# A change to a kernel

A Trainium2 kernel in Tile. Each change is traced through the code before it is run; then its result is given, and at the end why.

## The inputs

From the reference program:

~~~python
D_MODEL = 1024
BATCH = 1
SEQ = 1024
DEPTH = 2
CHUNK = 64
D_MIX = D_MODEL
D_RET = D_MIX // 2
D_SB = D_MIX - D_RET
RET_HEADS = 4
RET_HEAD_DIM = D_RET // RET_HEADS
SB_HEADS = 8
SB_HEAD_DIM = D_SB // SB_HEADS
Q_BLOCK = 128
ROPE_BASE = 10000.0
EPS = 1e-6
ADA_SCALE = 0.2
SPLIT_SIZES = [D_RET] * 4 + [D_SB] * 4
D_IN = sum(SPLIT_SIZES)
kernel_name = "hybrid_retention_stickbreaking_block"
_drawn_inputs = setup_inputs
def setup_inputs(seed: int = 0) -> dict:
    key = jax.random.key(seed)
    ks = jax.random.split(key, 8)
    f32 = jnp.float32
    x = jax.random.normal(ks[0], (BATCH, SEQ, D_MODEL), f32)
    c = jax.random.normal(ks[1], (BATCH, D_MODEL), f32)
    norm_g = 1.0 + 0.02 * jax.random.normal(ks[2], (DEPTH, D_MODEL), f32)
    w_ada = jax.random.normal(ks[3], (DEPTH, D_MODEL, 3 * D_MODEL), f32) * (ADA_SCALE * D_MODEL ** -0.5)
    b_ada = 0.02 * jax.random.normal(ks[4], (DEPTH, 3 * D_MODEL), f32)
    w_in = jax.random.normal(ks[5], (DEPTH, D_MODEL, D_IN), f32) * (D_MODEL ** -0.5)
    w_out = jax.random.normal(ks[6], (DEPTH, D_MIX, D_MODEL), f32) * (D_MIX ** -0.5)
    final_g = 1.0 + 0.02 * jax.random.normal(ks[7], (D_MODEL,), f32)
    return {"x": x, "c": c, "norm_g": norm_g, "w_ada": w_ada, "b_ada": b_ada,
            "w_in": w_in, "w_out": w_out, "final_g": final_g}
def setup_inputs(seed=0):
    import zlib
    import numpy as np
    out = dict(_drawn_inputs(seed))
    spreads = {}
    factors = {'norm_g': 8.0, 'b_ada': 3.616, 'final_g': 2.861}
    for name, (base, spread) in spreads.items():
        noise = np.random.default_rng([zlib.crc32(name.encode()), seed]).standard_normal(out[name].shape)
        drawn = base * np.exp(spread * noise) if base else spread * noise
        out[name] = __import__('jax').numpy.asarray(drawn.astype(out[name].dtype))
    for name, factor in factors.items():
        out[name] = (out[name] * factor).astype(out[name].dtype)
    return out
~~~

## The kernel

This version passes the check below.

~~~python
import math
from contextlib import ExitStack
import numpy as np
import concourse.bass as bass
import concourse.tile as tile
from concourse import mybir
from concourse._compat import with_exitstack
from concourse.masks import make_identity
F16 = mybir.dt.float16
BF16 = mybir.dt.bfloat16
F32 = mybir.dt.float32
AF = mybir.ActivationFunctionType
ALU = mybir.AluOpType
PSUM = bass.MemoryType.PSUM
DRAM = bass.MemoryType.DRAM
P = 128
S = 1024
D = 1024
DEPTH = 2
NK = D // P
NT = S // P
CH = 512
EPS = 1e-6
WS = 256.0
HS = 1.0
DS = 1.0 / (WS * HS)
AS = 256.0
def retention_constants():
    f = np.float32
    lg = np.log1p(-(f(2.0) ** (f(-5.0) - np.arange(4, dtype=f)))).astype(f)
    i = np.arange(P, dtype=f)
    m, c = i[:, None], i[None, :]
    same = (i[:, None] // 64) == (i[None, :] // 64)
    later = (c // 64) > (m // 64)
    scale = f(P ** -0.5)
    mask = np.zeros((P, 4, P), f)
    qdec = np.exp((i[:, None] + f(1.0)) * lg[None, :]).astype(np.float64)
    for h in range(4):
        dec = np.exp((np.abs(c - m) - (c + 1)).astype(np.float64) * lg[h])
        mask[:, h] = np.where(same | later, dec * np.exp((m - 127.0) * lg[h]), 0.0)
    kdec = (np.exp((f(127.0) - i)[:, None] * lg[None, :]) * scale).astype(f)
    bdec = [float(np.exp(f(P) * lg[h])) for h in range(4)]
    cols = np.concatenate([kdec * f(DS), EPS / qdec ** 2], 1).astype(f)
    return mask, cols, bdec
def rotary_constants():
    f = np.float32
    inv = (f(10000.0) ** (-np.arange(64, dtype=f) / f(64))).astype(f)
    ang = (np.arange(S, dtype=f)[:, None] * inv[None, :]).astype(f)
    cs = np.stack([np.cos(ang.astype(np.float64)), np.sin(ang.astype(np.float64))]) * DS
    return np.ascontiguousarray(
        cs.astype(f).reshape(2, NT, P, 64).transpose(2, 1, 0, 3)
    )
def diagonal_mask():
    i = np.arange(P)
    return np.where(i[None, :] < i[:, None], 0.0, -1e30).astype(np.float32)
MASK, COLS, BDEC = retention_constants()
class Engine:
    def __init__(self, flow, kind, real):
        self.flow, self.kind, self.real = flow, kind, real
    def __getattr__(self, name):
        real = getattr(self.real, name)
        def run(*args, **kw):
            ins_ = real(*args, **kw)
            outs = [kw.get("out", args[0] if args else None)]
            ins = [a for a in (*args[0 if "out" in kw else 1:], *(v for k, v in kw.items() if k != "out"))
                   if isinstance(a, bass.AP)]
            outs += [kw["accum_out"]] if "accum_out" in kw else []
            self.flow.note(self.kind, name, outs, ins)
            self.flow.log.append((ins_, self.kind, self.flow.st_, self.flow.clock[self.kind], outs[0].tensor.name))
        return run
class Flow:
    def __init__(self):
        self.clock = dict(pe=0.0, act=0.0, dve=0.0, pool=0.0, dma=0.0)
        self.streams = []
        self.done = {}
        self.ready = {}
        self.used = {}
        self.rings = {}
        self.big = set()
        self.bank = {}
        self.log = []
        self.end = 0.0
        self.n = 0
    def ring(self, tile, tag, bufs):
        r = self.rings.setdefault(tag, [])
        if len(r) >= bufs:
            self.used[tile.tensor.name] = self.used.get(r[-bufs], 0.0)
        r.append(tile.tensor.name)
        return tile
    def price(self, kind, name, outs, ins):
        n = outs[0].free_size()
        if kind == "pe":
            passes = 4 if ins[0].dtype == F32 else 1
            if name == "transpose":
                return 109 if passes == 4 else 64
            return max(n / 2.4, 30) * passes * (0.6 if outs[0].shape[0] == 64 else 1) + 2
        if kind == "act":
            scales = sum(1 for a in ins[1:] if a.free_size() == 1)
            return n / 1.2 + (51 if ins[0].space == PSUM else 93) + 93 * scales
        if kind == "dve":
            n = max([n] + [a.free_size() for a in ins])
            return (n + 65) / 0.96
        if kind == "pool":
            return (464 if name == "tensor_tensor" else 156) if n == 1 else 93 + 2.53 * n
        return outs[0].free_nbytes() * 128 / 360 + 50
    def part(self, a):
        name = a.tensor.name
        return (name, a.offset) if name in self.big else name
    def note(self, kind, name, outs, ins):
        t = self.clock[kind]
        for a in ins:
            t = max(t, self.ready.get(self.part(a), 0.0))
        for a in outs:
            t = max(t, self.used.get(a.tensor.name, 0.0))
        for a in (*ins, *outs):
            if a.space == PSUM:
                t = max([t] + [e + 60 for k, e in self.bank.get(a.tensor.name, {}).items() if k != kind])
        if kind == "dma":
            t = max(t, self.clock["pe"])
        e = t + self.price(kind, name, outs, ins)
        self.clock[kind] = e
        self.st_ = t
        for a in (*ins, *outs):
            if a.space == PSUM:
                self.bank.setdefault(a.tensor.name, {})[kind] = e
            if a.tensor.name not in self.big:
                self.used[a.tensor.name] = max(self.used.get(a.tensor.name, 0.0), e)
        e += 1900 if kind == "dma" else 60
        for a in outs:
            self.ready[self.part(a)] = max(self.ready.get(self.part(a), 0.0), e)
        self.end = e
    def mark(self, key):
        self.done[key] = self.end
    def spawn(self, rank, gen, needs=(), room=None, eng=None):
        self.n += 1
        self.streams.append([rank, self.n, gen, needs, room, eng, self.clock["pe"]])
    def at(self, s):
        rank, n, gen, needs, room, eng, t = s
        if room is not None and not room():
            return None
        for k in needs:
            if isinstance(k, bass.AP):
                t = max(t, self.ready[self.part(k)])
            elif k in self.done:
                t = max(t, self.done[k])
            else:
                return None
        if eng is not None:
            t = max(t, self.clock[eng] - 300)
        return t
    def run(self):
        while self.streams:
            can = [(t, s) for t, s in ((self.at(s), s) for s in self.streams) if t is not None]
            if not can:
                raise RuntimeError("no stream can go on: " + "; ".join(
                    f"{s[2].__name__} {[k for k in s[3] if isinstance(k, tuple)]}" for s in self.streams))
            ready = [s for t, s in can if t <= self.clock["pe"]]
            if ready:
                s = min(ready, key=lambda s: s[:2])
            else:
                t, s = min(can, key=lambda c: (c[0], c[1][0], c[1][1]))
                for m_ in self.streams:
                    if m_[0] == MAIN:
                        why = str([k[:2] if isinstance(k, tuple) else k.tensor.name for k in m_[3] if (self.done.get(k, 1e12) if isinstance(k, tuple) else self.ready[self.part(k)]) > self.clock["pe"]]) + (" room" if m_[4] is not None and not m_[4]() else "") + getattr(m_[2].gi_yieldfrom, "__name__", "")
                        self.why = getattr(self, "why", {}); self.why[why] = self.why.get(why, 0) + t - self.clock["pe"]
                self.clock["pe"] = t
            try:
                r = next(s[2])
            except StopIteration:
                self.streams.remove(s)
                continue
            r = r if isinstance(r, tuple) else (r,)
            s[3:6] = (*r, *((), None, None)[len(r):])
class Room:
    def __init__(self, n):
        self.n = n
    def has(self, n=1):
        return lambda: self.n >= n
DRAIN, FEED, RETAIN, NORM, ATTEND, ADAPT, MAIN = range(7)
@with_exitstack
def trunk(ctx: ExitStack, tc, x, c, norm_g, w_ada, b_ada, w_in, w_out, final_g,
          rot, rmask, rcols, dmask, out):
    nc = tc.nc
    flow = Flow()
    pe, act, dve, pool, sp = (Engine(flow, k, e) for k, e in (
        ("pe", nc.tensor), ("act", nc.scalar), ("dve", nc.vector), ("pool", nc.gpsimd), ("dma", nc.sync)))
    const = ctx.enter_context(tc.tile_pool(name="const", bufs=1))
    big = ctx.enter_context(tc.tile_pool(name="big", bufs=1))
    wk = ctx.enter_context(tc.tile_pool(name="wk", bufs=2))
    ps = ctx.enter_context(tc.tile_pool(name="ps", bufs=2, space=PSUM))
    dram = ctx.enter_context(tc.tile_pool(name="dram", bufs=1, space=DRAM))
    ctx.enter_context(tc.manual_schedule())
    N4 = 6
    room4, roomq, roomv, rooms = Room(N4), Room(2), Room(2), Room(2)
    roomr, roomw, rooma = Room(2), Room(2), Room(1)
    roomat, roomst, roomt, roomrot = Room(4), Room(3), Room(4), Room(2)
    def f4(name):
        return flow.ring(wk.tile([P, 1024], F32, tag="f4", bufs=N4, name=name), "f4", N4)
    def f2(name, tag="f2", bufs=4):
        return flow.ring(wk.tile([P, 512], F32, tag=tag, bufs=bufs, name=name), tag, bufs)
    def bank(name, tag="g", bufs=5):
        return flow.ring(ps.tile([P, 512], F32, tag=tag, bufs=bufs, name=name), tag, bufs)
    def apart(tile):
        flow.big.add(tile.tensor.name)
        return tile
    ident = const.tile([P, P], F32, name="ident")
    make_identity(nc, ident)
    identb = const.tile([P, P], BF16, name="identb")
    dve.tensor_copy(identb, ident)
    ones = const.tile([P, P], F32, name="ones")
    pool.memset(ones, 1.0)
    nhalf = const.tile([P, 1], F32, name="nhalf")
    pool.memset(nhalf, -0.5)
    x_v = x.rearrange("o (b p) d -> (o b) p d", p=P)
    out_v = out.rearrange("o (b p) d -> (o b) p d", p=P)
    x1 = dram.tile([NT, P, D], F32, name="x1")
    x2 = dram.tile([NT, P, D], F32, name="x2")
    c_sb = const.tile([P, NK], F32, name="c_sb")
    sp.dma_start(out=c_sb, in_=c.rearrange("o (p k) -> (o p) k", k=NK))
    rows = const.tile([64, P], F32, name="rows")
    sp.dma_start(out=rows[0:48], in_=b_ada.rearrange("l (r q) -> (l r) q", q=P))
    sp.dma_start(out=rows[48:64], in_=norm_g.rearrange("l (r q) -> (l r) q", q=P))
    c_act = const.tile([P, NK], F32, name="c_act")
    act.activation(c_act, c_sb, AF.Sigmoid)
    dve.tensor_mul(c_act, c_act, c_sb)
    bg = const.tile([P, 64], F32, name="bg")
    bgp = bank("bgp")
    pe.transpose(bgp[:, :64], rows, ident[:64, :64])
    dve.tensor_copy(bg, bgp[:, :64])
    rcols_sb = const.tile([P, 8], F32, name="rcols_sb")
    dmask_sb = const.tile([P, P], BF16, name="dmask_sb")
    def load_constants():
        d32 = f2("d32")
        sp.dma_start(out=d32[:, :P], in_=dmask)
        dve.tensor_copy(dmask_sb, d32[:, :P])
        sp.dma_start(out=rcols_sb, in_=rcols)
    shs = [const.tile([P, NK], F32, name=f"sh{l}") for l in range(DEPTH)]
    s1s = [const.tile([P, NK], F32, name=f"s1{l}") for l in range(DEPTH)]
    gates = {}
    def staged(srcs, use, ahead=2):
        sts = []
        for k in range(len(srcs)):
            while len(sts) < min(k + ahead + 1, len(srcs)):
                if len(sts) > k and not roomst.n:
                    break
                yield (), roomst.has()
                roomst.n -= 1
                st = f2("wst", "wst", 3)
                src = srcs[len(sts)]
                dst = st if len(src.shape) == 2 else st.rearrange("p (s q) -> p s q", s=4)
                sp.dma_start(out=dst, in_=src)
                sts.append(st)
            yield [sts[k]], None, "dve"
            yield from use(k, sts[k])
            roomst.n += 1
    def ada_half(l, third, hf):
        acc = f2("acc", "ada", 1)
        src = w_ada[l].rearrange("(p k) f -> p k f", k=NK)
        f0 = third * D + hf * 512
        def use(k, st):
            if k == 0:
                dve.tensor_scalar(acc, st, c_act[:, 0:1], None, op0=ALU.mult)
            else:
                dve.scalar_tensor_tensor(out=acc, in0=st, scalar=c_act[:, k:k + 1], in1=acc,
                                         op0=ALU.mult, op1=ALU.add)
            yield ()
        yield from staged([src[:, k, f0:f0 + 512] for k in range(NK)], use)
        yield [acc]
        return acc
    def modulation(l):
        for third, m in ((1, s1s[l]), (0, shs[l])):
            for hf in range(2):
                acc = yield from ada_half(l, third, hf)
                pt = bank("pm")
                for k in range(4):
                    pe.matmul(pt[:, k:k + 1], acc[:, k * P:(k + 1) * P], ones[:, 0:1],
                              start=True, stop=True)
                c0 = l * 24 + third * 8 + hf * 4
                dve.tensor_add(m[:, hf * 4:hf * 4 + 4], pt[:, :4], bg[:, c0:c0 + 4])
            if third == 1:
                dve.tensor_scalar(m, m, 1.0, HS, op0=ALU.add, op1=ALU.mult)
                dve.tensor_mul(m, m, bg[:, 48 + l * 8:48 + l * 8 + 8])
            else:
                dve.tensor_scalar(m, m, HS, None, op0=ALU.mult)
        flow.mark(("mod", l))
    def gate_rows(l):
        gate = wk.tile([P, D], F32, tag="gate", bufs=1, name="gate")
        sp.dma_start(out=gate, in_=b_ada[l:l + 1, 2 * D:3 * D].broadcast_to([P, D]))
        for hf in range(2):
            acc = yield from ada_half(l, 2, hf)
            pt = bank("pg")
            pe.matmul(pt, ones, acc, start=True, stop=True)
            gs = gate[:, hf * 512:(hf + 1) * 512]
            dve.tensor_add(gs, pt, gs)
        gates[l] = gate
        flow.mark(("gate", l))
    def adapt(l):
        yield from gate_rows(l)
        if l + 1 < DEPTH:
            yield from modulation(l + 1)
    def rstd_of(xt, junk):
        ss = wk.tile([P, 1], F32, tag="ss", bufs=4, name="ss")
        act.activation(junk, xt, AF.Square, accum_out=ss)
        ms = wk.tile([P, 1], F32, tag="ms", bufs=4, name="ms")
        pool.tensor_scalar(ms, ss, 1.0 / D, EPS, op0=ALU.mult, op1=ALU.add)
        r = wk.tile([P, 1], F32, tag="rs", bufs=4, name="rs")
        pool.tensor_tensor(out=r, in0=ms, in1=nhalf[:, 0:1], op=ALU.pow)
        return r
    def normalised(xt):
        xn = f4("xn")
        r = rstd_of(xt, xn)
        yield [r]
        act.mul(xn, xt, r[:, 0:1])
        return xn
    H = {}
    def h_chunk(l, ch, xns):
        if ch == 0:
            H[l] = (apart(big.tile([P, NK, S], F16, tag="hh", name="hh")),
                    apart(big.tile([P, NK, S], F16, tag="hl", name="hl")))
        hh, hl = H[l]
        for k in range(NK):
            yield xns, roomt.has(), "dve"
            roomt.n -= 1
            pt = bank("pht")
            for j in range(4):
                pe.transpose(pt[:, j * P:(j + 1) * P], xns[j][:, k * P:(k + 1) * P], ident)
            h32 = f2("h32")
            dve.tensor_scalar(h32, pt, s1s[l][:, k:k + 1], shs[l][:, k:k + 1],
                              op0=ALU.mult, op1=ALU.add)
            sl = slice(ch * CH, (ch + 1) * CH)
            flow.spawn(DRAIN, h_parts(l, ch, k, sl, h32), [h32])
        room4.n += 4
    def h_parts(l, ch, k, sl, h32):
        hh, hl = H[l]
        act.copy(hh[:, k, sl], h32)
        yield [hh[:, k, sl]]
        dve.tensor_sub(hl[:, k, sl], h32, hh[:, k, sl])
        flow.mark(("h", l, ch, k))
        roomt.n += 1
    W = {}
    def feed():
        for g, pieces in groups:
            yield (), roomw.has()
            roomw.n -= 1
            wh = apart(wk.tile([P, NK, 512], F16, tag="wh", bufs=2, name="wh"))
            wl = apart(wk.tile([P, NK, 512], F16, tag="wl", bufs=2, name="wl"))
            W[g] = (wh, wl)
            def use(k, st):
                act.mul(wh[:, k], st, WS)
                yield [wh[:, k]], None, "dve"
                dve.scalar_tensor_tensor(out=wl[:, k], in0=st, scalar=WS, in1=wh[:, k],
                                         op0=ALU.mult, op1=ALU.subtract)
                flow.mark(("w", g, k))
            yield from staged([pieces(k) for k in range(NK)], use)
    def in_pieces(l, first, off):
        src = w_in[l].rearrange("(k p) (s q) -> k p s q", p=P, s=8)
        return lambda k: src[k][:, first:first + 4, off:off + P]
    def out_pieces(l, hf):
        src = w_out[l].rearrange("(k p) f -> k p f", p=P)
        return lambda k: src[k][:, hf * 512:(hf + 1) * 512]
    groups = []
    for l in range(DEPTH):
        for i in range(4):
            groups.append((("P", l, i), in_pieces(l, 4, i * P)))
            groups.append((("R", l, i), in_pieces(l, 0, i * P)))
        for hf in range(2):
            groups.append((("O", l, hf), out_pieces(l, hf)))
    def three(acc, ah, al, bh, bl, keys):
        for k in range(NK):
            yield keys(k)
            pe.matmul(acc, ah(k), bh(k), start=(k == 0), stop=False)
            pe.matmul(acc, ah(k), bl(k), start=False, stop=False)
            pe.matmul(acc, al(k), bh(k), start=False, stop=(k == NK - 1))
    Y = {}
    Q = {}
    def stick_project(l, p):
        hh, hl = H[l]
        g = ("P", l, p)
        yield [("w", g, 0)], lambda: roomq.n >= 1 and roomv.n
        roomq.n -= 1
        roomv.n -= 1
        wh, wl = W[g]
        q2 = [apart(wk.tile([P, S], F16, tag="q2", bufs=4, name=f"q2{j}")) for j in range(2)]
        k2 = [apart(wk.tile([P, 2, S], F16, tag="k2", bufs=4, name=f"k2{j}")) for j in range(2)]
        vh = [apart(wk.tile([P, 4, P], F16, tag="vh", bufs=4, name=f"vh{j}")) for j in range(2)]
        vl = [apart(wk.tile([P, 4, P], F16, tag="vl", bufs=4, name=f"vl{j}")) for j in range(2)]
        sgs = [None, None]
        Q[l, p] = q2, k2, vh, vl, sgs
        def project(col, ch):
            acc = bank("acc", "pj", 2)
            cs = slice(col * P, (col + 1) * P)
            ts = slice(ch * CH, (ch + 1) * CH)
            yield from three(acc, lambda k: wh[:, k, cs], lambda k: wl[:, k, cs],
                             lambda k: hh[:, k, ts], lambda k: hl[:, k, ts],
                             lambda k: [("w", g, k), ("h", l, ch, k)])
            return acc
        def queries(col, ch, acc):
            ts = slice(ch * CH, (ch + 1) * CH)
            fl = wk.tile([P, 2, CH], F16, tag="fl", bufs=1, name="fl")
            act.mul(fl[:, 0], acc, DS)
            yield [fl]
            dve.scalar_tensor_tensor(out=fl[:, 1], in0=acc, scalar=DS, in1=fl[:, 0],
                                     op0=ALU.mult, op1=ALU.subtract)
            yield [fl]
            for j in range(2):
                rows_j = slice(64 * j, 64 * j + 64)
                for up in range(2):
                    rows_u = slice(64 * up, 64 * up + 64)
                    if col == 0:
                        sp.dma_start(out=q2[j][rows_u, ts], in_=fl[rows_j, up])
                    else:
                        sp.dma_start(out=k2[j][rows_u, :, ts], in_=fl[rows_j])
            flow.mark(("qk"[col], l, p, ch))
        def values(ch, acc):
            v32 = f2("v32", "v32", 2)
            act.mul(v32, acc, DS)
            yield [v32]
            pt = bank("pvt")
            for j in range(4):
                pe.transpose(pt[:, j * P:(j + 1) * P], v32[:, j * P:(j + 1) * P], ident)
            pv = pt.rearrange("p (j e) -> p j e", j=4)
            yield [pt]
            act.copy(vh[ch], pv)
            yield [vh[ch]]
            dve.tensor_sub(vl[ch], pv, vh[ch])
            flow.mark(("v", l, p, ch))
        def gates_of(ch, acc):
            yield (), roomt.has()
            roomt.n -= 1
            sig = f2("sig")
            act.activation(sig, acc, AF.Sigmoid, scale=DS)
            sg = wk.tile([P, CH], F32, tag="sgs", bufs=2, name="sg")
            yield [sig]
            dve.scalar_tensor_tensor(out=sg, in0=acc, scalar=DS, in1=sig, op0=ALU.mult, op1=ALU.mult)
            sgs[ch] = sg
            roomt.n += 1
            flow.mark(("sg", l, p, ch))
        for ch in range(2):
            for col in range(3):
                acc = yield from project(col, ch)
                flow.spawn(DRAIN, values(ch, acc) if col == 2 else queries(col, ch, acc), [acc])
            if ch == 0:
                flow.spawn(ATTEND, attend(l, p))
        for ch in range(2):
            acc = yield from project(3, ch)
            yield (), rooms.has()
            rooms.n -= 1
            flow.spawn(DRAIN, gates_of(ch, acc), [acc])
        roomw.n += 1
    def attend(l, p):
        yield (), rooma.has()
        rooma.n -= 1
        at = {}
        for b in range(NT):
            for j in range(2):
                ch = b // 4
                need = [(o, l, p, i) for i in range(ch + 1) for o in "qk"]
                yield need, room4.has(2)
                room4.n -= 2
                flow.spawn(ATTEND, head_block(l, p, b, j, at))
            if b == 0:
                flow.spawn(ATTEND, weigh(l, p, at))
    def head_block(l, p, b, j, at):
        q2, k2 = Q[l, p][:2]
        n = (b + 1) * P
        beta = f4("beta")
        keep = f4("keep")
        for s0 in range(0, n, 512):
            w = min(512, n - s0)
            z = bank("z")
            qb = q2[j][:, b * P:(b + 1) * P]
            pe.matmul(z[:, :w], qb, k2[j][:, 0, s0:s0 + w], start=True, stop=False)
            if s0 + w == n:
                pe.matmul(z[:, w - P:w], identb, dmask_sb, start=False, stop=False)
            pe.matmul(z[:, :w], qb, k2[j][:, 1, s0:s0 + w], start=False, stop=True)
            yield [z]
            act.activation(keep[:, s0:s0 + w], z[:, :w], AF.Sigmoid, scale=-0.125)
            act.activation(beta[:, s0:s0 + w], z[:, :w], AF.Sigmoid, scale=0.125)
            if s0 + w < n:
                yield (), None, "act"
        if b == NT - 1:
            roomq.n += 0.5
        yield [keep], None, "dve"
        kr = keep[:, :n][:, ::-1]
        dve.tensor_tensor_scan(out=kr, data0=kr, data1=kr, initial=1.0,
                               op0=ALU.mult, op1=ALU.bypass)
        yield [keep, beta], None, "dve"
        dve.scalar_tensor_tensor(out=beta[:, :n - 1], in0=beta[:, :n - 1], scalar=AS,
                                 in1=keep[:, 1:n], op0=ALU.mult, op1=ALU.mult)
        room4.n += 1
        keys = [("tr", l, p, *((b, 0) if j else (b - 1, 1)))] if b + j else []
        nt = (b + 4) // 4
        yield [beta, *keys], roomat.has(nt), "dve"
        roomat.n -= nt
        flow.mark(("tr", l, p, b, j))
        parts = []
        for g0 in range(0, b + 1, 4):
            m = min(4, b + 1 - g0)
            pt = bank("pat")
            for i in range(m):
                pe.transpose(pt[:, i * P:(i + 1) * P],
                             beta[:, (g0 + i) * P:(g0 + i + 1) * P], ident)
            ah = wk.tile([P, 512], F16, tag="ah", bufs=4, name="ah")
            al = wk.tile([P, 512], F16, tag="al", bufs=4, name="al")
            parts.append((ah, al))
            yield [pt]
            act.copy(ah[:, :m * P], pt[:, :m * P])
            yield [ah], None, "dve"
            dve.tensor_sub(al[:, :m * P], pt[:, :m * P], ah[:, :m * P])
        room4.n += 1
        at[b, j] = parts
        flow.mark(("at", l, p, b, j))
    def weigh(l, p, at):
        vh, vl, sgs = Q[l, p][2:]
        yh, yl = Y[l]
        for b in range(NT):
            yield [("at", l, p, b, 0), ("at", l, p, b, 1), ("v", l, p, b // 4)]
            if b % 4 == 0:
                av = bank("av", "av", 1)
            os = slice((b % 4) * P, (b % 4 + 1) * P)
            for sb in range(b + 1):
                i = slice((sb % 4) * P, (sb % 4 + 1) * P)
                for r in range(3):
                    for j in range(2):
                        ah, al = at[b, j][sb // 4]
                        v = (vh, vh, vl)[r]
                        a = (ah, al, ah)[r]
                        pe.matmul(av[64 * j:64 * j + 64, os], v[sb // 4][:, sb % 4, 64 * j:64 * j + 64],
                                  a[:, i], start=(sb == 0 and r == 0), stop=(sb == b and r == 2))
            roomat.n += 2 * ((b + 4) // 4)
            if b % 4 == 3:
                ch = b // 4
                if ch == 1:
                    roomv.n += 1
                yield [av, ("sg", l, p, ch)], roomt.has()
                roomt.n -= 1
                ts = slice(ch * CH, (ch + 1) * CH)
                y32 = f2("y32")
                dve.scalar_tensor_tensor(out=y32, in0=av, scalar=1.0 / AS, in1=sgs[ch],
                                         op0=ALU.mult, op1=ALU.mult)
                rooms.n += 1
                yield [y32]
                act.copy(yh[:, 4 + p, ts], y32)
                yield [yh[:, 4 + p, ts]]
                dve.tensor_sub(yl[:, 4 + p, ts], y32, yh[:, 4 + p, ts])
                roomt.n += 1
                flow.mark(("ys", l, p, ch))
        rooma.n += 1
    def retention_project(l, h):
        hh, hl = H[l]
        g = ("R", l, h)
        yield [("w", g, 0)]
        wh, wl = W[g]
        state = [None]
        mask = wk.tile([P, P], F32, tag="rmask", name="mask")
        sp.dma_start(out=mask, in_=rmask[:, h])
        for b in range(NT):
            ts = slice(b * P, (b + 1) * P)
            yield (), roomrot.has()
            roomrot.n -= 1
            turn = wk.tile([P, 2, 64], F32, tag="rot", bufs=2, name="turn")
            sp.dma_start(out=turn, in_=rot[:, b])
            acc = bank("acc", "pj", 2)
            yield from three(acc, lambda k: hh[:, k, ts], lambda k: hl[:, k, ts],
                             lambda k: wh[:, k], lambda k: wl[:, k],
                             lambda k: [("w", g, k), ("h", l, b // 4, k)])
            yield (), roomr.has()
            roomr.n -= 1
            flow.spawn(DRAIN, retain(l, h, b, acc, state, turn, mask), [acc, turn])
        roomw.n += 1
    def retain(l, h, b, acc, state, turn, mask):
        yh, yl = Y[l]
        ts = slice(b * P, (b + 1) * P)
        qk = acc[:, 0:256].rearrange("p (a f) -> p a f", a=4)
        gs = wk.tile([P, P], F32, tag="rg", bufs=2, name="rg")
        act.activation(gs, acc[:, 384:512], AF.Sigmoid, scale=DS)
        vd = wk.tile([P, P], F32, tag="rvd", name="rvd")
        act.mul(vd, acc[:, 256:384], rcols_sb[:, h:h + 1])
        yield [vd]
        t1 = wk.tile([P, 4, 64], F32, tag="rt1", bufs=1, name="t1")
        t2 = wk.tile([P, 4, 64], F32, tag="rt2", bufs=1, name="t2")
        cos = turn[:, 0:1, :].broadcast_to([P, 4, 64])
        sin = turn[:, 1:2, :].broadcast_to([P, 4, 64])
        dve.tensor_tensor(out=t1, in0=qk, in1=cos, op=ALU.mult)
        dve.tensor_tensor(out=t2, in0=qk, in1=sin, op=ALU.mult)
        roomrot.n += 1
        dve.scalar_tensor_tensor(out=gs, in0=acc[:, 384:512], scalar=DS, in1=gs,
                                 op0=ALU.mult, op1=ALU.mult)
        rk = wk.tile([P, 4, 64], F32, tag="rk", name="rk")
        pool.tensor_tensor(out=rk[:, 0::2], in0=t1[:, 0::2], in1=t2[:, 1::2], op=ALU.subtract)
        pool.tensor_tensor(out=rk[:, 1::2], in0=t1[:, 1::2], in1=t2[:, 0::2], op=ALU.add)
        rk_f = rk.rearrange("p a f -> p (a f)")
        yield [rk, vd]
        pt = bank("pqk")
        pe.transpose(pt[:, 0:P], rk_f[:, 0:P], ident)
        pe.transpose(pt[:, P:2 * P], rk_f[:, P:], ident)
        qkT = wk.tile([P, 2 * P], F32, tag="rqkT", name="rqkT")
        yield [pt]
        act.copy(qkT, pt[:, :2 * P])
        old = state[0]
        if b < NT - 1:
            pkv = bank("psc")
            pe.matmul(pkv[:, 0:P], rk_f[:, P:], vd, start=True, stop=True)
            new = wk.tile([P, P], F32, tag="rst", bufs=3, name="rst")
            yield [pkv]
            if b == 0:
                dve.tensor_copy(new, pkv[:, 0:P])
            else:
                dve.scalar_tensor_tensor(out=new, in0=old, scalar=BDEC[h], in1=pkv[:, 0:P],
                                         op0=ALU.mult, op1=ALU.add)
            state[0] = new
        yield [qkT]
        psc = bank("psc")
        pe.matmul(psc[:, 0:P], qkT[:, P:], qkT[:, 0:P], start=True, stop=True)
        sm = wk.tile([P, P], F32, tag="rsm", name="rsm")
        yield [psc]
        dve.tensor_mul(sm, psc[:, 0:P], mask)
        yield [sm] + ([old] if b else [])
        po = bank("po")
        if b > 0:
            pe.matmul(po[:, 0:P], qkT[:, 0:P], old, start=True, stop=False)
        pe.matmul(po[:, 0:P], sm, vd, start=(b == 0), stop=True)
        yield [po]
        st = wk.tile([P, 6], F32, tag="rbs", name="rbs")
        dve.bn_stats(out=st, in_=po[:, 0:P])
        mv = wk.tile([P, 2], F32, tag="rmv", name="rmv")
        dve.bn_aggr(out=mv, in_=st)
        ve = wk.tile([P, 1], F32, tag="rve", name="rve")
        pool.tensor_tensor(out=ve, in0=mv[:, 1:2], in1=rcols_sb[:, 4 + h:5 + h], op=ALU.add)
        rs = wk.tile([P, 1], F32, tag="rrs", name="rrs")
        pool.tensor_tensor(out=rs, in0=ve, in1=nhalf[:, 0:1], op=ALU.pow)
        y0 = wk.tile([P, P], F32, tag="ry0", name="ry0")
        dve.scalar_tensor_tensor(out=y0, in0=po[:, 0:P], scalar=mv[:, 0:1], in1=gs,
                                 op0=ALU.subtract, op1=ALU.mult)
        yield [rs, y0]
        act.mul(y0, y0, rs[:, 0:1])
        yield [y0]
        py = bank("py")
        pe.transpose(py[:, 0:P], y0, ident)
        yield [py]
        act.copy(yh[:, h, ts], py[:, 0:P])
        yield [yh[:, h, ts]]
        dve.tensor_sub(yl[:, h, ts], py[:, 0:P], yh[:, h, ts])
        flow.mark(("yr", l, h, b))
        roomr.n += 1
    def out_project(l, hf, xres, xnew, fg):
        yh, yl = Y[l]
        last = l == DEPTH - 1
        g = ("O", l, hf)
        fs = slice(hf * 512, (hf + 1) * 512)
        yield [("w", g, 0)]
        wh, wl = W[g]
        for t in range(NT):
            ts = slice(t * P, (t + 1) * P)
            if hf:
                yield (), room4.has(2)
                room4.n -= 2
                xt = f4("xt")
                sp.dma_start(out=xt[:, 0:512], in_=xnew[t][:, 0:512])
                sp.dma_start(out=xt[:, 512:], in_=xres[t][:, fs])
                xs = xt[:, 512:]
            else:
                xs = f2("xh", "v32", 2)
                sp.dma_start(out=xs, in_=xres[t][:, fs])
            acc = bank("acc", "pj", 2)
            yield from three(acc, lambda k: yh[:, k, ts], lambda k: yl[:, k, ts],
                             lambda k: wh[:, k], lambda k: wl[:, k],
                             lambda k: [("w", g, k), ("gate", l),
                                        ("yr", l, k, t) if k < 4 else ("ys", l, k - 4, t // 4)])
            flow.spawn(DRAIN, residual(l, hf, t, acc, xs, xt if hf else None, xnew, fg), [acc, xs])
        roomw.n += 1
    def residual(l, hf, t, acc, xs, xt, xnew, fg):
        fs = slice(hf * 512, (hf + 1) * 512)
        yield (), roomt.has()
        up = f2("up")
        dve.scalar_tensor_tensor(out=up, in0=acc, scalar=1.0 / WS, in1=gates[l][:, fs],
                                 op0=ALU.mult, op1=ALU.mult)
        dve.tensor_add(xs, xs, up)
        yield [xs]
        if hf == 0 or l + 1 < DEPTH:
            sp.dma_start(out=xnew[t][:, fs], in_=xs)
        if hf:
            flow.spawn(NORM, finish(l, t, xt, fg), [xt])
    xns = {}
    def finish(l, t, xt, fg):
        if l + 1 < DEPTH:
            xns[t] = yield from normalised(xt)
            room4.n += 1
            if t % 4 == 3:
                flow.spawn(NORM, h_chunk(l + 1, t // 4, [xns[t - 3 + j] for j in range(4)]),
                           [("mod", l + 1)])
        else:
            xn = f4("xn")
            r = rstd_of(xt, xn)
            yield [r]
            dve.scalar_tensor_tensor(out=xn, in0=xt, scalar=r[:, 0:1], in1=fg,
                                     op0=ALU.mult, op1=ALU.mult)
            room4.n += 2
            sp.dma_start(out=out_v[t], in_=xn)
    def layers():
        xres = x_v
        for l in range(DEPTH):
            last = l == DEPTH - 1
            Y[l] = (apart(big.tile([P, NK, S], F16, tag="yh", name="yh")),
                    apart(big.tile([P, NK, S], F16, tag="yl", name="yl")))
            yield [("h", l, 0, 0)]
            for i in range(4):
                yield from stick_project(l, i)
                if i == 0:
                    flow.spawn(ADAPT, adapt(l))
                yield from retention_project(l, i)
            fg = None
            if last:
                yield (), room4.has()
                room4.n -= 1
                fg = f4("fg")
                sp.dma_start(out=fg, in_=final_g.rearrange("(o d) -> o d", o=1).broadcast_to([P, D]))
            xnew = (x1, x2)[l]
            for hf in range(2):
                yield from out_project(l, hf, xres, xnew, fg)
            xres = xnew
    def start():
        for t in range(NT):
            yield (), room4.has(2)
            room4.n -= 2
            xt = f4("xt")
            sp.dma_start(out=xt, in_=x_v[t])
            yield [xt]
            xns[t] = yield from normalised(xt)
            room4.n += 1
            if t % 4 == 3:
                if t == 3:
                    yield from modulation(0)
                    flow.spawn(FEED, feed())
                yield from h_chunk(0, t // 4, [xns[t - 3 + j] for j in range(4)])
            if t == 3:
                load_constants()
    flow.spawn(NORM, start())
    flow.spawn(MAIN, layers())
    try:
        flow.run()
        import builtins; builtins.FLOW = flow
        print("model", flow.clock, {k: round(v / 1000, 1) for k, v in sorted(flow.why.items(), key=lambda x: -x[1])})
    except RuntimeError:
        print({k: v.n for k, v in dict(r4=room4, q=roomq, v=roomv, s=rooms, r=roomr, w=roomw, a=rooma, at=roomat, st=roomst).items()}, list(flow.done)[-5:])
        raise
_INS = ["x", "c", "norm_g", "w_ada", "b_ada", "w_in", "w_out", "final_g"]
def kernel(**inputs):
    import concourse.bacc as bacc
    from concourse.bass_utils import run_bass_kernel_spmd
    nc = bacc.Bacc("TRN2", target_bir_lowering=False, num_devices=1)
    arrays, args = {}, []
    consts = {"rot": rotary_constants(), "rmask": MASK, "rcols": COLS,
              "dmask": diagonal_mask()}
    for name in [*_INS, *consts]:
        a = np.ascontiguousarray(inputs[name] if name in inputs else consts[name])
        arrays[f"in_{name}_dram"] = a
        args.append(nc.dram_tensor(f"in_{name}_dram", a.shape, mybir.dt.from_np(a.dtype),
                                   kind="ExternalInput").ap())
    args.append(nc.dram_tensor("out_0_dram", (1, S, D), F32, kind="ExternalOutput").ap())
    with tile.TileContext(nc) as tc:
        trunk(tc, *args)
    r = run_bass_kernel_spmd(nc, [arrays], core_ids=[0])
    return r.results[0]["out_0_dram"]
~~~

## The check

Each version is built for the chip and then run in the instruction-level simulator with its race detector on. The run must end, and the outputs must be finite and agree with the reference within bounds. A version can fail by a data race, a semaphore race, a deadlock, NaN or inf, wrong values, a read of memory that it has not written, or a refusal by the build. The simulator fills memory that was never written with NaN and refuses most reads of bytes that still belong to an earlier tile. Tile gives a tile its slot at its first write; tiles of one tag take their slots in the order in which the code first writes them, while other ready work may be reordered; a deadlock over slots is found when the kernel is built.

## Change 1, to the kernel above

~~~diff
--- before.py
+++ after.py
@@ -22,8 +22,7 @@
 CH = 512
 EPS = 1e-6
 WS = 256.0
-HS = 1.0
-DS = 1.0 / (WS * HS)
+DS = 1.0 / WS
 AS = 256.0
 def retention_constants():
     f = np.float32
@@ -193,7 +192,7 @@
     N4 = 6
     room4, roomq, roomv, rooms = Room(N4), Room(2), Room(2), Room(2)
     roomr, roomw, rooma = Room(2), Room(2), Room(1)
-    roomat, roomst, roomt, roomrot = Room(4), Room(3), Room(4), Room(2)
+    roomat, roomst, roomt, roomrot, roomsl = Room(4), Room(3), Room(4), Room(2), Room(2)
     def f4(name):
         return flow.ring(wk.tile([P, 1024], F32, tag="f4", bufs=N4, name=name), "f4", N4)
     def f2(name, tag="f2", bufs=4):
@@ -227,6 +226,9 @@
     bgp = bank("bgp")
     pe.transpose(bgp[:, :64], rows, ident[:64, :64])
     dve.tensor_copy(bg, bgp[:, :64])
+    for l in range(DEPTH):
+        b1 = bg[:, l * 24 + 8:l * 24 + 16]
+        dve.tensor_scalar(b1, b1, 1.0, None, op0=ALU.add)
     rcols_sb = const.tile([P, 8], F32, name="rcols_sb")
     dmask_sb = const.tile([P, P], BF16, name="dmask_sb")
     def load_constants():
@@ -278,11 +280,9 @@
                 c0 = l * 24 + third * 8 + hf * 4
                 dve.tensor_add(m[:, hf * 4:hf * 4 + 4], pt[:, :4], bg[:, c0:c0 + 4])
             if third == 1:
-                dve.tensor_scalar(m, m, 1.0, HS, op0=ALU.add, op1=ALU.mult)
                 dve.tensor_mul(m, m, bg[:, 48 + l * 8:48 + l * 8 + 8])
-            else:
-                dve.tensor_scalar(m, m, HS, None, op0=ALU.mult)
-        flow.mark(("mod", l))
+        for k in range(NK):
+            flow.mark(("mod", l, k))
     def gate_rows(l):
         gate = wk.tile([P, D], F32, tag="gate", bufs=1, name="gate")
         sp.dma_start(out=gate, in_=b_ada[l:l + 1, 2 * D:3 * D].broadcast_to([P, D]))
@@ -294,6 +294,32 @@
             dve.tensor_add(gs, pt, gs)
         gates[l] = gate
         flow.mark(("gate", l))
+    def first_slice(i, scale, shift):
+        acc = f2("acc", "ada", 1)[:, 0:256]
+        for r in range(NK):
+            yield [scale], None, "dve"
+            if r == 0:
+                dve.tensor_scalar(acc, scale[:, r], c_act[:, 0:1], None, op0=ALU.mult)
+            else:
+                dve.scalar_tensor_tensor(out=acc, in0=scale[:, r], scalar=c_act[:, r:r + 1], in1=acc,
+                                         op0=ALU.mult, op1=ALU.add)
+        yield [acc, shift]
+        pt = bank("pm")
+        for k in range(2):
+            ks = slice(k * P, (k + 1) * P)
+            pe.matmul(pt[:, k:k + 1], acc[:, ks], ones[:, 0:1], start=True, stop=True)
+            for r in range(NK):
+                pe.matmul(pt[:, 2 + k:3 + k], shift[:, r, ks], c_act[:, r:r + 1],
+                          start=(r == 0), stop=(r == NK - 1))
+        two = slice(2 * i, 2 * i + 2)
+        s1, sh = s1s[0][:, two], shs[0][:, two]
+        yield [pt]
+        dve.tensor_add(s1, pt[:, 0:2], bg[:, 8:16][:, two])
+        dve.tensor_mul(s1, s1, bg[:, 48:56][:, two])
+        dve.tensor_add(sh, pt[:, 2:4], bg[:, 0:8][:, two])
+        for k in range(2):
+            flow.mark(("mod", 0, 2 * i + k))
+        roomsl.n += 1
     def adapt(l):
         yield from gate_rows(l)
         if l + 1 < DEPTH:
@@ -319,7 +345,7 @@
                     apart(big.tile([P, NK, S], F16, tag="hl", name="hl")))
         hh, hl = H[l]
         for k in range(NK):
-            yield xns, roomt.has(), "dve"
+            yield [*xns, ("mod", l, k)], roomt.has(), "dve"
             roomt.n -= 1
             pt = bank("pht")
             for j in range(4):
@@ -339,7 +365,7 @@
         roomt.n += 1
     W = {}
     def feed():
-        for g, pieces in groups:
+        for g, pieces in groups[1:]:
             yield (), roomw.has()
             roomw.n -= 1
             wh = apart(wk.tile([P, NK, 512], F16, tag="wh", bufs=2, name="wh"))
@@ -372,6 +398,10 @@
             pe.matmul(acc, ah(k), bl(k), start=False, stop=False)
             pe.matmul(acc, al(k), bh(k), start=False, stop=(k == NK - 1))
     Y = {}
+    def y_of(l):
+        if l not in Y:
+            Y[l] = [apart(big.tile([P, NK, S], F16, tag=t, name=t)) for t in ("yh", "yl")]
+        return Y[l]
     Q = {}
     def stick_project(l, p):
         hh, hl = H[l]
@@ -435,17 +465,40 @@
             sgs[ch] = sg
             roomt.n += 1
             flow.mark(("sg", l, p, ch))
-        for ch in range(2):
+        def drain(col, ch, acc):
+            f = (lambda: queries(col, ch, acc), lambda: queries(col, ch, acc),
+                 lambda: values(ch, acc), lambda: gates_of(ch, acc))[col]
+            flow.spawn(DRAIN, f(), [acc])
+        def begin():
+            accs = [bank("acc", "pj", 2), bank("acc", "pj", 2), bank("acc"), bank("acc")]
+            ts = slice(0, CH)
+            for k in range(NK):
+                yield [("w", g, k), ("h", l, 0, k)]
+                for col, acc in enumerate(accs):
+                    cs = slice(col * P, (col + 1) * P)
+                    pe.matmul(acc, wh[:, k, cs], hh[:, k, ts], start=(k == 0), stop=False)
+                    pe.matmul(acc, wh[:, k, cs], hl[:, k, ts], start=False, stop=False)
+                    pe.matmul(acc, wl[:, k, cs], hh[:, k, ts], start=False, stop=(k == NK - 1))
+                    if col < 3:
+                        yield ()
+            yield (), rooms.has()
+            rooms.n -= 1
+            for col, acc in enumerate(accs):
+                drain(col, 0, acc)
+        if p == 0:
+            yield from begin()
+            flow.spawn(ATTEND, attend(l, p))
+        for ch in range(p == 0, 2):
             for col in range(3):
                 acc = yield from project(col, ch)
-                flow.spawn(DRAIN, values(ch, acc) if col == 2 else queries(col, ch, acc), [acc])
-            if ch == 0:
+                drain(col, ch, acc)
+            if p and ch == 0:
                 flow.spawn(ATTEND, attend(l, p))
-        for ch in range(2):
+        for ch in range(p == 0, 2):
             acc = yield from project(3, ch)
             yield (), rooms.has()
             rooms.n -= 1
-            flow.spawn(DRAIN, gates_of(ch, acc), [acc])
+            drain(3, ch, acc)
         roomw.n += 1
     def attend(l, p):
         yield (), rooma.has()
@@ -512,7 +565,6 @@
         flow.mark(("at", l, p, b, j))
     def weigh(l, p, at):
         vh, vl, sgs = Q[l, p][2:]
-        yh, yl = Y[l]
         for b in range(NT):
             yield [("at", l, p, b, 0), ("at", l, p, b, 1), ("v", l, p, b // 4)]
             if b % 4 == 0:
@@ -534,6 +586,7 @@
                     roomv.n += 1
                 yield [av, ("sg", l, p, ch)], roomt.has()
                 roomt.n -= 1
+                yh, yl = y_of(l)
                 ts = slice(ch * CH, (ch + 1) * CH)
                 y32 = f2("y32")
                 dve.scalar_tensor_tensor(out=y32, in0=av, scalar=1.0 / AS, in1=sgs[ch],
@@ -569,7 +622,7 @@
             flow.spawn(DRAIN, retain(l, h, b, acc, state, turn, mask), [acc, turn])
         roomw.n += 1
     def retain(l, h, b, acc, state, turn, mask):
-        yh, yl = Y[l]
+        yh, yl = y_of(l)
         ts = slice(b * P, (b + 1) * P)
         qk = acc[:, 0:256].rearrange("p (a f) -> p a f", a=4)
         gs = wk.tile([P, P], F32, tag="rg", bufs=2, name="rg")
@@ -644,7 +697,7 @@
         flow.mark(("yr", l, h, b))
         roomr.n += 1
     def out_project(l, hf, xres, xnew, fg):
-        yh, yl = Y[l]
+        yh, yl = y_of(l)
         last = l == DEPTH - 1
         g = ("O", l, hf)
         fs = slice(hf * 512, (hf + 1) * 512)
@@ -687,8 +740,7 @@
             xns[t] = yield from normalised(xt)
             room4.n += 1
             if t % 4 == 3:
-                flow.spawn(NORM, h_chunk(l + 1, t // 4, [xns[t - 3 + j] for j in range(4)]),
-                           [("mod", l + 1)])
+                flow.spawn(NORM, h_chunk(l + 1, t // 4, [xns[t - 3 + j] for j in range(4)]))
         else:
             xn = f4("xn")
             r = rstd_of(xt, xn)
@@ -701,8 +753,6 @@
         xres = x_v
         for l in range(DEPTH):
             last = l == DEPTH - 1
-            Y[l] = (apart(big.tile([P, NK, S], F16, tag="yh", name="yh")),
-                    apart(big.tile([P, NK, S], F16, tag="yl", name="yl")))
             yield [("h", l, 0, 0)]
             for i in range(4):
                 yield from stick_project(l, i)
@@ -719,22 +769,55 @@
             for hf in range(2):
                 yield from out_project(l, hf, xres, xnew, fg)
             xres = xnew
+    def first_norm(t, xt):
+        room4.n -= 1
+        xns[t] = yield from normalised(xt)
+        room4.n += 1
+        if t % 4 == 3:
+            flow.spawn(NORM, h_chunk(0, t // 4, [xns[t - 3 + j] for j in range(4)]))
+    def first_weights(k, st):
+        wh, wl = W[groups[0][0]]
+        act.mul(wh[:, k], st, WS)
+        yield [wh[:, k]], None, "dve"
+        dve.scalar_tensor_tensor(out=wl[:, k], in0=st, scalar=WS, in1=wh[:, k],
+                                 op0=ALU.mult, op1=ALU.subtract)
+        flow.mark(("w", groups[0][0], k))
+        roomst.n += 1
     def start():
-        for t in range(NT):
-            yield (), room4.has(2)
-            room4.n -= 2
+        for t in range(4):
+            room4.n -= 1
             xt = f4("xt")
             sp.dma_start(out=xt, in_=x_v[t])
-            yield [xt]
-            xns[t] = yield from normalised(xt)
-            room4.n += 1
-            if t % 4 == 3:
-                if t == 3:
-                    yield from modulation(0)
-                    flow.spawn(FEED, feed())
-                yield from h_chunk(0, t // 4, [xns[t - 3 + j] for j in range(4)])
-            if t == 3:
-                load_constants()
+            flow.spawn(NORM, first_norm(t, xt), [xt], room4.has())
+        src = w_ada[0].rearrange("(p k) f -> p k f", k=NK)
+        roomw.n -= 1
+        g, pieces = groups[0]
+        W[g] = [apart(wk.tile([P, NK, 512], F16, tag=t, bufs=2, name=t)) for t in ("wh", "wl")]
+        both = [big.tile([P, 2, NK, 256], F32, tag=t, name="ada") for t in ("yh", "yl")]
+        for i in range(4):
+            yield (), roomsl.has()
+            roomsl.n -= 1
+            halves = []
+            for j in range(2):
+                st = both[j][:, i % 2]
+                f0 = (1 - j) * D + i * 256
+                sp.dma_start(out=st, in_=src[:, :, f0:f0 + 256])
+                halves.append(st)
+            flow.spawn(FEED, first_slice(i, *halves), halves)
+            for k in (2 * i, 2 * i + 1):
+                yield (), roomst.has()
+                roomst.n -= 1
+                st = f2("wst", "wst", 3)
+                sp.dma_start(out=st.rearrange("p (s q) -> p s q", s=4), in_=pieces(k))
+                flow.spawn(FEED, first_weights(k, st), [st])
+        load_constants()
+        for t in range(4, NT):
+            yield (), room4.has(2)
+            room4.n -= 1
+            xt = f4("xt")
+            sp.dma_start(out=xt, in_=x_v[t])
+            flow.spawn(NORM, first_norm(t, xt), [xt], room4.has())
+        flow.spawn(FEED, feed())
     flow.spawn(NORM, start())
     flow.spawn(MAIN, layers())
     try:
~~~

### Trace

1. Hunks in order.
 - `HS` goes and `DS = 1.0 / WS`. `roomsl = Room(2)` is new.
 - `bg` scale columns 8:16 and 32:40 get +1 in place.
 - `modulation` loses its +1 and `HS` ops and marks `("mod", l, k)`.
 - New `first_slice` uses tag `ada` (one slot), bank `pm`, `s1s[0]` and `shs[0]`.
 - `h_chunk` waits for `("mod", l, k)`. `feed` takes `groups[1:]`.
 - `y_of` makes `yh`/`yl` on demand.
 - `begin` holds four accumulators, two in `pj` and two in `g`, for p == 0.
 - `first_norm`, `first_weights` and a new `start` stage `w_ada` in tags `yh`/`yl`.

2. Scale factors. `HS` was 1.0, so `DS` is unchanged. Column `bg[:, l*24+8 : l*24+16]` is the third==1 bias, because `c0 = l*24 + 8 + hf*4`. Adding 1 there once replaces the later add; the product with norm_g follows in both paths. Shift columns 0:8 and gate columns are untouched. Values agree.

3. Slice indices. `f0 = (1 - j) * D + i * 256`: j=0 reads 1024 + 256i (scale), j=1 reads 256i (shift). For i=3 these are 1792:2048 and 768:1024. Each load is [128, 8, 256] into `both[j][:, i % 2]`, also [128, 8, 256]. The row is p*8+k, matching `c_act[p, k]`. The matmul with `shift[:, r, ks]` as stationary and `c_act[:, r:r + 1]` as moving gives [128, 1] for feature 256i+128k+p, which is column 2i+k. That is what `two` addresses.

4. Do the groups in one `pm` bank damage each other? Order for k=0: column 0 opens and closes, then column 2 opens at r=0 and closes at r=7. For k=1, column 1's start clears bits of the bank. The Trainium skill's PSUM page says bits are cleared and not data, and column 2 needs no more adds. Column 3 then runs alone, so no two groups are open together.

5. Staging bytes. `both` is 2·8·256·4 = 16384 B per partition; `yh` is 8·1024·2 = 16384 B. Does `yh` take its slot before the last slice read? The first write to `yh` comes in `weigh` or `retain`. Both follow `begin`, whose k=7 trip needs `("h", 0, 0, 7)`, hence `("mod", 0, 7)`, marked after slice 3's last operation. For layer 1, `y_of(1)` follows MAIN's whole `out_project(0)`. This closes.

6. Can slice i=2 overwrite region 0 before slice 0 has read it? `roomsl.n += 1` stands at the end of a slice. It would fail if slice 1 finished first. Both share rank FEED and wait on the same two tensors, whose `ready` is a maximum, and ties go to the lower n. Slice 0 therefore runs ahead; later, slice 1's wait on `shift` and slice 2's initial wait on both halves meet the same time, and slice 1 wins.

7. Tag `ada` has one slot. Slice 1's first DVE write wakes at DVE clock − 300, slice 0's matmuls at DVE clock + 60. The write can precede the matmuls in the code. DVE then waits for PE. Those matmuls need earlier DVE work, the shift load and a free `g` bank. `pht` banks are written and read in one step, and `roomt` allows four unfinished steps, so too few DVE reads can pile up behind the blocked write in 360 ns. No cycle is visible.

8. f4 slots, six. Start takes four `xt` (room 2). Norm 0 and norm 1 take `xn` (room 0); each finish gives one back, so norms 2 and 3 follow, leaving 2. `xt4` takes one, and norm 4 takes the other and returns one. `xt5` needs `has(2)` and waits for `h_chunk`'s `+= 4`. In chunk 1, head blocks with b < 4 need only chunk-0 q, k, v, so their slots return. `fg` already lives across many f4 tiles, so slots are not a strict rotation.

9. Does norm 3 finish before norm 2, leaving `xns[2]` unset? Loads, ACT and Pool times are monotone in t and ties go to lower n, so no.

10. Weights. `W[g]` is made with `roomw` 2→1, and `feed` starts at ("R",0,0). Each k takes one of three `wst` slots and `first_weights` returns it after both reads are issued. `load_constants` runs in the same step as the k=7 load, before `begin` can finish, so `rcols_sb` and `dmask_sb` have writers before their readers.

11. `begin`: each of four banks sees start at k=0 and last write at k=7, one group per bank. PSUM is 5+2+1 = 8 banks. Other `g` users have three banks left, and `values` and `gates_of` read the two long ones.

12. `fl` has one slot, and `queries(0)` and `queries(1)` now start together. `act.mul(fl1)` is issued before fl0's DVE write and six DMAs in total are issued across both. ACT waits for fl0's DMAs. Is there a cycle through SP? It needs a DMA ahead of fl0's that depends on an ACT op behind fl1. A `wst` reload from `feed` is such a DMA: it follows `act.mul(wh)` and the DVE subtract. With DVE idle, fl0's DMAs are issued about 1.2 µs after the start (540 + 600 + 60 ns), while a weight copy behind fl1 reaches its subtract at about 1.6 µs or later.

13. Correction to step 12: the count is two DMAs per j for each column, four per `queries`. A backlog on DVE could invert the order, since `feed` wakes at DVE clock − 300. In layer 0, `feed` starts only after xt5..xt7 are queued, so its first weight lands about 7 µs after `h_chunk`'s end, against a `begin` end near 4 to 6 µs. In layer 1, eight pieces take roughly 10 µs inside a `begin` of about 20 µs. The cycle looks missed, though with modest margin.

14. `pj` banks after `begin`: ch 1's first matmul may precede `queries`' DVE read in the code. That read needs only ACT and earlier DVE work, and DRAIN outranks NORM, so an `h32` op seldom gets ahead. In layer 1, residual(7) is likewise chosen before column 1.

15. Weighing: values, indices, bank groups and slot aliasing close. The riskiest new access is the doubled use of the single `fl` slot, kept from a cycle by fl0's DMAs being issued before any dependent reload. A build deadlock there is the residual risk; the forecast is a pass.

Verdict before the run: it passes the check (chance of passing: 72 in 100).

### Result

The version passed the check.

## Why change 1 passed

A near version deadlocked:

~~~text
DeadlockException: Deadlock detected!
Tile xt_317 (needed by I-318, InstDMACopy from kernel.py::62) is waiting for a slot of tag 'f4' of pool 'wk' (bufs=6); all of that tag's slots are held by xn_128, xn_135, xn_143, xn_151, xt_313, xt_315.
If the tiles on a line above must be live at the same time, raise bufs= for their tag or give some of them another tag.
  line 841, in kernel: with tile.TileContext(nc) as tc:
~~~

From that version to this one:

~~~diff
--- before.py
+++ after.py
@@ -399,4 +399,8 @@
             pe.matmul(acc, al(k), bh(k), start=False, stop=(k == NK - 1))
     Y = {}
+    def y_of(l):
+        if l not in Y:
+            Y[l] = [apart(big.tile([P, NK, S], F16, tag=t, name=t)) for t in ("yh", "yl")]
+        return Y[l]
     Q = {}
     def stick_project(l, p):
@@ -562,5 +566,4 @@
     def weigh(l, p, at):
         vh, vl, sgs = Q[l, p][2:]
-        yh, yl = Y[l]
         for b in range(NT):
             yield [("at", l, p, b, 0), ("at", l, p, b, 1), ("v", l, p, b // 4)]
@@ -584,4 +587,5 @@
                 yield [av, ("sg", l, p, ch)], roomt.has()
                 roomt.n -= 1
+                yh, yl = y_of(l)
                 ts = slice(ch * CH, (ch + 1) * CH)
                 y32 = f2("y32")
@@ -619,5 +623,5 @@
         roomw.n += 1
     def retain(l, h, b, acc, state, turn, mask):
-        yh, yl = Y[l]
+        yh, yl = y_of(l)
         ts = slice(b * P, (b + 1) * P)
         qk = acc[:, 0:256].rearrange("p (a f) -> p a f", a=4)
@@ -694,5 +698,5 @@
         roomr.n += 1
     def out_project(l, hf, xres, xnew, fg):
-        yh, yl = Y[l]
+        yh, yl = y_of(l)
         last = l == DEPTH - 1
         g = ("O", l, hf)
@@ -750,6 +754,4 @@
         for l in range(DEPTH):
             last = l == DEPTH - 1
-            Y[l] = (apart(big.tile([P, NK, S], F16, tag="yh", name="yh")),
-                    apart(big.tile([P, NK, S], F16, tag="yl", name="yl")))
             yield [("h", l, 0, 0)]
             for i in range(4):
@@ -769,4 +771,5 @@
             xres = xnew
     def first_norm(t, xt):
+        room4.n -= 1
         xns[t] = yield from normalised(xt)
         room4.n += 1
@@ -811,8 +814,8 @@
         for t in range(4, NT):
             yield (), room4.has(2)
-            room4.n -= 2
+            room4.n -= 1
             xt = f4("xt")
             sp.dma_start(out=xt, in_=x_v[t])
-            flow.spawn(NORM, first_norm(t, xt), [xt])
+            flow.spawn(NORM, first_norm(t, xt), [xt], room4.has())
         flow.spawn(FEED, feed())
     flow.spawn(NORM, start())
~~~

The change rewrites who pays for the six `f4` slots at the start. It holds because `room4` now counts every live tile.

Four `xt` take it from 6 to 2. Each `first_norm` takes one for `xn` with `room4.n -= 1` and returns one for the dead `xt`, so after four norms it stands at 2: four `xn` live, two slots free. `xt` 4 takes one and its norm is spawned with `room4.has()`. `xt` 5 needs `room4.has(2)` and waits for `h_chunk`'s `room4.n += 4`.

The near version had no decrement in `first_norm` but kept the `+= 1`. The count rose back to 6 while four `xn` were live. With `room4.n -= 2` per load, three more loads were admitted (6, 4, 2), so seven tiles wanted six slots. The message shows exactly this: four `xn`, `xt_313` and `xt_315` hold the slots, and `xt_317` waits.

It does not print the rest of the cycle. Likely the norms' new `xn` writes queued behind that load's slot, holding up on ACT the copies that `h_chunk`'s drains need. The deciding rule, from the check's text, the message and the kernel's `tc.manual_schedule()`, is that same-tag tiles are first written in code order, each engine keeps the order written, and a slot cycle is found at build.

The `y_of` lines also differ. The message names only `f4`, and a slot goes to a tile at its first write, so they are likely unrelated; not run separately.

On a chip. No chip run of this version is shown, and a pass in the simulator leaves that open.

The trace in hindsight. The forecast was right. Step 8 decided it: its count of 2 after four norms, and of `xt5` waiting for `+= 4`, matches the code, and the near version's message shows what that count prevents.

Step 12 is false in "six DMAs in total are issued across both": each `queries` issues four, so eight. Step 13 gives four per `queries`.

The pass settles for this build that the one-slot `ada` and `fl` rings of steps 7, 12 and 13 close no cycle, and that the region reuse of step 6 gives no failure. Those steps rested on estimated times from the kernel's own price model, so the margins stay unmeasured.

To carry over. When a change splits a load-and-normalise loop into spawned streams over one ring of slots, recount the room variable against the live tiles: for it to count every live tile, each tile's allocation has to be covered by a decrement, its own or a shared one such as `room4.n -= 2`, before any increment that returns another tile's slot.
